# A change to a kernel

A Trainium2 kernel in raw Bass. Each change is traced through the code before it is run; then its result is given, and at the end why.

## The inputs

From the reference program:

~~~python
D_MODEL = 1024
BATCH = 1
SEQ = 128
DEPTH = 2
DEC_BATCH = 1
DEC_SEQ = 256
PAST_LEN = 128
GRID_W = 64
ROPE_BASE = 10000.0
EPS = 1e-6
Q_BLOCK = 128
N_ATTN = (DEPTH + 1) // 2
N_SSD = DEPTH // 2
A_HEADS = 4
A_DQK = 64
A_DV = 2 * A_DQK
A_QK_W = A_HEADS * 2 * A_DQK
A_V_W = A_HEADS * A_DV
B_HEADS = 4
B_NOPE = 128
B_ROPE = 64
B_DQK = B_NOPE + B_ROPE
B_DV = 128
B_Q_LORA = 384
B_KV_LORA = 256
ATTN_SPLITS = (A_QK_W, 2 * A_QK_W, 2 * A_QK_W + A_V_W, 2 * A_QK_W + A_V_W + B_Q_LORA,
               2 * A_QK_W + A_V_W + B_Q_LORA + B_KV_LORA)
ATTN_IN = 2 * A_QK_W + A_V_W + B_Q_LORA + B_KV_LORA + B_ROPE
ATTN_OUT = A_HEADS * A_DV + B_HEADS * B_DV
SSD_DI = 2 * D_MODEL
SSD_P = 64
SSD_H = SSD_DI // SSD_P
SSD_N = 128
SSD_G = 4
SSD_CONV = 3
SSD_CHUNK = 128
SSD_CONV_DIM = SSD_DI + 2 * SSD_G * SSD_N
SSD_IN = SSD_DI + SSD_CONV_DIM + 2 * SSD_H
SSD_SPLITS = (SSD_DI, SSD_DI + SSD_CONV_DIM)
XBC_SPLITS = (SSD_DI, SSD_DI + SSD_G * SSD_N)
N_EXPERTS = 16
TOP_K = 2
~~~

The reference program's inputs, by name, type and shape:

~~~text
x_prompt: float32 [1, 128, 1024]
x_sample: float32 [1, 256, 1024]
cache_a_k: float32 [1, 1, 128, 4, 2, 64]
cache_a_v: float32 [1, 1, 128, 4, 128]
cache_b_ckv: float32 [1, 1, 128, 256]
cache_b_krope: float32 [1, 1, 128, 64]
state_ssd: float32 [1, 1, 2, 32, 64, 128]
c: float32 [1, 1024]
c_ctx: float32 [1024]
mod_w: float32 [2, 1024, 6144]
mod_b: float32 [2, 6144]
norm1_g: float32 [2, 1024]
norm2_g: float32 [2, 1024]
attn_w_in: float32 [1, 1024, 2240]
a_qk_g: float32 [1, 2, 64]
a_lambda: float32 [1, 4, 64]
a_sub_g: float32 [1, 128]
b_qa_g: float32 [1, 384]
b_wq_up: float32 [1, 384, 768]
b_kva_g: float32 [1, 256]
b_wkv_up: float32 [1, 256, 1024]
b_qk_g: float32 [1, 2, 192]
attn_w_out: float32 [1, 1024, 1024]
ssd_w_in: float32 [1, 1024, 5184]
ssd_conv_w: float32 [1, 3, 3072]
ssd_conv_b: float32 [1, 3072]
ssd_dt_bias: float32 [1, 2, 32]
ssd_a_log: float32 [1, 2, 32]
ssd_d: float32 [1, 32]
ssd_norm_g: float32 [1, 2048]
ssd_w_out: float32 [1, 2048, 1024]
router_w: float32 [1024, 16]
router_bias: float32 [16]
moe_w_in: float32 [2, 16, 1024, 512]
moe_w_out: float32 [2, 16, 256, 1024]
shared_w_in: float32 [2, 1024, 512]
shared_w_out: float32 [2, 256, 1024]
~~~

## The kernel

This version passes the check below. Parts that the changes do not touch are left out, as marked.

~~~python
from contextlib import ExitStack
import numpy as np
import concourse.bass as bass
from concourse import mybir
F32 = mybir.dt.float32
F32R = mybir.dt.float32r
ALU = mybir.AluOpType
ACT = mybir.ActivationFunctionType
AX = mybir.AxisListType
P = 128
D = 1024
KC = D // P
# ... lines 13 to 15 left out
TILES = NTOK // P
# ... lines 17 to 28 left out
PAST = slice(128, 256)
# ... lines 30 to 33 left out
SSD_G = 4
XCH = 16
PIECE = 2048
RAW = 3
SPL = 3
JOB_BANKS = 6
# ... lines 40 to 45 stand in the diff
MOD_GROUPS = PIECE // 512
MOD_W = 2 * PIECE // P
D_EXP = 256
PER_GRP = NEXP // NGRP
# ... lines 50 to 54 left out
def expert_order():
    def up(i):
        return [f"u{i}_{part}" for part in range(UP_PARTS)]
    def down(i):
        return [f"d{i}_{part}" for part in range(DOWN_PARTS)]
# ... lines 60 to 66 left out
_VEC = [("c", 16), ("norm_g", 64), ("gq_a", 1), ("gk_a", 1), ("sub_g", 1), ("bqa_g", 3), ("bkva_g", 2),
        ("gq_bn", 1), ("gq_br", 1), ("gk_bn", 1), ("gk_br", 1), ("rbias", 16),
        ("conv_w", 72), ("conv_b", 24), ("ssd_d", 16), ("ssd_g", 16), ("dt_bias", 64), ("a_log", 64),
        ("router", 128)]
_KONST = [("ident", 128), ("ones", 128), ("eps", 1), ("one", 1), ("rank16", 16), ("rank4", 4)]
# ... lines 72 to 101 left out
def plan_jobs():
# ... lines 103 to 106 left out
    for u in range(len(UNITS) + 2):
        if u < len(UNITS):
            names += [f"S{u}_0", f"S{u}_1"] if UNITS[u][0] == "A" else [f"S{u}_0"]
        if turned_at(u) is not None:
            names.append(f"turn{turned_at(u)}")
        if u >= 2:
            names.append(f"W{u - 2}")
        if 0 <= u - SUM_AT < HEADS:
            names.append(f"N_o{u - SUM_AT}")
# ... lines 116 to 136 left out
    for hg in range(2 * SSD_G):
# ... lines 138 to 151 left out
JOB, BANK_OF = plan_jobs()
# ... lines 153 to 193 left out
def build(nc, inp, out):
    ctx = ExitStack()
    with ctx:
# ... lines 197 to 200 left out
            def put(self, name, shape, dt=F32):
                t = nc.alloc_sbuf_tensor_at(name, [P] + shape, dt, offset=self.at)
                self.at += (int(np.prod(shape)) * 4 + 31) // 32 * 32
                assert self.at <= self.end, (name, self.at)
                return t
# ... lines 206 to 288 left out
        xf = mz.put("xf", [XCH, NTOK])
# ... lines 290 to 292 left out
        bc = mz.put("bc", [8, NTOK])
        kssd = mz.put("kssd", [KSSD_W])
        dts_at = mz.at
        dts = mz.put("dts", [8, TILES * 64])
# ... lines 297 to 301 left out
        mk = Map(mz.at)
        s0 = mk.put("s0", [2, 512])
        s1a = mk.put("s1a", [512])
        s1b = nc.alloc_sbuf_tensor_at("s1b", [P, 512], F32, offset=dts_at + TILES * 64 * 4)
# ... lines 306 to 319 stand in the diff
        squares = [sq, sq, msq, ysq]
        bank = [ctx.enter_context(nc.psum_tensor(f"bank{i}", [P, 512], F32)) for i in range(8)]
        acs_dram = nc.dram_tensor("acs_rows", [64, NTOK], F32).ap()
        def sem(name):
            return ctx.enter_context(nc.semaphore(name))
        raw_in = [sem(f"raw_in{i}") for i in range(RAW)]
        hi_done, lo_done, mod_used = sem("hi_done"), sem("lo_done"), sem("mod_used")
        jobs_done = sem("jobs_done")
        bank_taken = [sem(f"bank_taken{i}") for i in range(JOB_BANKS)]
        tables_in, x_in, katt_in, cache_in, kssd_in = (
            sem("tables_in"), sem("x_in"), sem("katt_in"), sem("cache_in"), sem("kssd_in"))
        silc_zero, silc_ready = sem("silc_zero"), sem("silc_ready")
        modrow_ready, mod_turned, mod_ready = sem("modrow_ready"), sem("mod_turned"), sem("mod_ready")
        cos_done = sem("cos_done")
        rstd_ready, xr_ready = sem("rstd_ready"), sem("xr_ready")
        sq_ready, sq_used, h32_ready, hhi_ready, hlo_ready = (
            sem("sq_ready"), sem("sq_used"), sem("h32_ready"), sem("hhi_ready"), sem("hlo_ready"))
        dve_step = sem("dve_step")
        lam_in, lam_prod, lam_exp = sem("lam_in"), sem("lam_prod"), sem("lam_exp")
        asq_ready, rms_ready, roped = sem("asq_ready"), sem("rms_ready"), sem("roped")
        nmax_ready, w_ready = sem("nmax_ready"), sem("w_ready")
        o_done, o_taken, osq_ready, o_normed, ohi_ready, olo_ready = (
            sem("o_done"), sem("o_taken"), sem("osq_ready"), sem("o_normed"), sem("ohi_ready"), sem("olo_ready"))
        rhi_ready, rlo_ready, member_ready, groups_ready, place_ready, kmoe_in = (
            sem("rhi_ready"), sem("rlo_ready"), sem("member_ready"), sem("groups_ready"), sem("place_ready"),
            sem("kmoe_in"))
        hid_hi_ready, hid_lo_ready = sem("hid_hi_ready"), sem("hid_lo_ready")
        class LoopSems:
            def __init__(self, layer):
                def own(name):
                    return sem(f"{name}_{layer}")
# ... lines 351 to 362 left out
        y_zeroed = sem("y_zeroed")
        def block_count(eng):
            return eng.value_load(blk_grp[0:1, BLOCK_COLS:BLOCK_COLS + 1], min_val=MIN_BLOCKS, max_val=MAX_BLOCKS)
        def last_block(eng):
            return eng.value_load(blk_grp[0:1, BLOCK_COLS + 1:BLOCK_COLS + 2], min_val=MIN_BLOCKS - 1,
# ... lines 368 to 381 stand in the diff
        def v(name, i=0, n=None):
            a, b = VEC[name]
            return vec[:, a + i:(a + i + n if n else b)]
        def k(name, i=0, n=None):
            a, b = KONST[name]
            return kon[:, a + i:(a + i + n if n else b)]
# ... lines 388 to 396 left out
        def finished(eng, job):
            eng.wait_ge(jobs_done, job + 1)
        def taken(eng, job):
            b, before = BANK_OF[job]
            eng.wait_ge(bank_taken[b], before + 1)
# ... lines 402 to 408 left out
        def bk(job):
            return bank[BANK_OF[job][0]]
# ... lines 411 to 416 left out
        def _(sp):
# ... lines 418 to 427 left out
            def moe(layer):
# ... lines 429 to 431 left out
                for slot in range(SLOTS):
                    sp.sem_inc(ls.e_lo[slot], 1)
# ... lines 434 to 453 left out
        def _(pool):
            def low_part(q):
                pool.wait_ge(hi_done, q + 1)
                pos = AT[SPLITS[q]]
                pool.tensor_tensor(wlo[:, q % SPL, :], raw[:, pos % RAW, :], whi[:, q % SPL, :].bitcast(F32),
                                   ALU.subtract).then_inc(lo_done, 1)
            def moe(layer):
# ... lines 461 to 465 left out
                with pool.Fori(0, block_count(pool)) as it:
                    for j in range(GRP_UNITS):
                        if by_pool(j):
                            pool.wait_ge(ls.e_hi, it * GRP_UNITS + (j + 1))
                            pool.tensor_tensor(unit(wlo, j), unit(raw, j), unit(whi, j).bitcast(F32),
                                               ALU.subtract).then_inc(ls.e_lo[j % SLOTS], 1)
            nlow = [0]
            def low_to(name):
                while nlow[0] <= SPLIT_NO[name]:
                    low_part(nlow[0])
                    nlow[0] += 1
# ... lines 477 to 482 left out
            low_to("bqc2kr")
            scaled_x(0)
            low_to("va_hi")
            cos2 = ka("cos").unsqueeze(1).to_broadcast([P, 2, NLAT])
            pool.wait_ge(katt_in, 16)
            for i, tgt in enumerate(rope_targets(q_a, k_a, q_br, k_br)):
                finished(pool, JOB[f"rope{i}"])
                pool.tensor_tensor(tgt, tgt, cos2, ALU.mult).then_inc(cos_done, 1)
            low_to("sb0")
            scaled_x(1)
            low_to("sd0")
            moe(0)
# ... lines 495 to 525 stand in the diff
                                   ALU.subtract).then_inc(ylo_ready, 1)
            low_to("sb1")
            scaled_x(3)
            low_to("sd1")
            moe(1)
        @block.scalar
        def _(act):
# ... lines 533 to 550 left out
            def norm(phase, x_jobs):
# ... lines 552 to 559 left out
                took(act.activation(rstd[:, :], bk(n)[:, 0:NTOK], ACT.Sqrt, bias=k("eps"), scale=1.0 / D), n)
# ... lines 561 to 580 left out
            act.activation(lam[:, 2:4], lam[:, 0:2], ACT.Exp).then_inc(lam_exp, 1)
# ... lines 582 to 590 left out
            def b(job, w=NTOK):
                return bk(JOB[job])[:, 0:w]
# ... lines 593 to 652 left out
            for u in range(len(UNITS) + 2):
                if u < len(UNITS):
# ... lines 655 to 659 left out
                    for i in range(2 if kind == "A" else 1):
                        job = JOB[f"S{u}_{i}"]
                        took(act.activation(e_sb[:, u % 2, i, 0:nk], bk(job)[:, 0:nk], ACT.Exp,
                                            bias=stat[:, u % 2, i:i + 1], scale=1.0,
# ... lines 664 to 676 left out
                if 0 <= u - ROOT_AT < HEADS:
# ... lines 678 to 684 left out
                    took(act.activation(ars[:, i % 3, 0:NTOK], bk(n)[:, 0:NTOK], ACT.Sqrt, bias=k("eps"),
                                        scale=1.0 / P), n)
# ... lines 687 to 698 left out
            def moe(layer, x_jobs):
# ... lines 700 to 750 left out
                def result_hi(it):
                    act.wait_ge(ls.e_used[(GRP_UNITS - 1) % SLOTS], it * SLOT_USES + (1 + SLOT_USES))
                    for half in range(2):
                        act.copy(yhi_e[:, bass.ds(it, 1), half * 512:(half + 1) * 512],
                                 bank[Y_BANK + half][:, :].unsqueeze(1)).then_inc(ls.y_hi_ready, 1)
# ... lines 756 to 788 left out
                for slot in range(SLOTS):
                    act.sem_inc(ls.e_used[slot], 1)
# ... lines 791 to 812 left out
            took(act.copy(acsT[0:64, :], bk(n)[0:64, 0:NTOK]), n)
            act.activation(dts[:, 7, 0:64], v("a_log"), ACT.Exp).then_inc(dt_exp, 1)
            def conv_in(job, i):
# ... lines 816 to 818 left out
                act.copy(cv[:, i % 2, 1:1 + NPROMPT], bk(job)[:, 0:NPROMPT])
                took(act.copy(cv[:, i % 2, 2 + NPROMPT:2 + NTOK], bk(job)[:, NPROMPT:NTOK]), job)
            def conv_silu(i, dst, c):
                act.wait_ge(conv_ready, i + 1)
                bias = v("conv_b", c, 1)
                act.activation(dst[:, 0:NPROMPT], ct[:, i % 2, 0:NPROMPT], ACT.Silu, bias=bias)
                act.activation(dst[:, NPROMPT:NTOK], ct[:, i % 2, NPROMPT + 1:NTOK + 1], ACT.Silu,
                               bias=bias).then_inc(conv_out, 1)
            act.wait_ge(pads_ready, 1)
            chunk = [(JOB[f"bc{i}"], bc[:, i, :], XCH + i) for i in range(8)]
            chunk += [(JOB[f"xs{i}"], xf[:, i, :], i) for i in range(XCH)]
# ... lines 830 to 835 left out
            act.activation(dts[:, 2, :], dts[:, 1, :], ACT.Exp, scale=-1.0).then_inc(dt_exp, 1)
            act.wait_ge(dt_biased, 2)
            act.activation(dts[:, 5, :], dts[:, 3, :], ACT.Ln).then_inc(dt_ln, 1)
# ... lines 839 to 847 left out
            act.activation(dts[:, 6, :], bk(n)[:, 192:384], ACT.Exp)
            took(act.copy(dts[:, 5, :], bk(n)[:, 0:192]), n)
            n = JOB["cs1"]
            finished(act, n)
            took(act.activation(dts[:, 3, :], bk(n)[:, 0:192], ACT.Exp), n)
            conv_step(4)
            conv_step(5)
            split_to("xsw0")
            n = JOB["csT"]
            finished(act, n)
# ... lines 858 to 863 stand in the diff
                split_to(f"xsw{i + 1}" if i < 7 else "zw0")
                conv_step(8 + 2 * i)
                conv_step(9 + 2 * i)
            conv_step(24)
            for i in range(8):
                split_to(f"zw{i + 1}" if i < 7 else "sow0")
                for c in (2 * i, 2 * i + 1):
                    n = JOB[f"z{c}"]
                    finished(act, n)
                    took(act.activation(z[:, c, :], bk(n)[:, 0:NTOK], ACT.Silu), n)
# ... lines 874 to 886 stand in the diff
                    act.wait_ge(s0_decayed, 2 * (hg - 1))
                act.dma_start(s0[:, hg % 2, :].rearrange("p (r c) -> p r c", r=2),
                              inp["s0T"][:, :, hg * 256:(hg + 1) * 256]).then_inc(s0_in[hg % 2], 16)
            act.wait_ge(acs_out, 16)
# ... lines 891 to 893 left out
            fetch_rows(1)
            def turned_out(hg):
                if hg % 2 == 0:
                    n = JOB[f"bt{hg // 2}"]
# ... lines 898 to 926 stand in the diff
                        out_of(f"st{hg}_0", (pf[:, :], bk(JOB[f"st{hg}_0"])[:, 0:512]))
                        taken(act, JOB[f"st{hg}_0"])
                        for dr in range(2):
                            act.dma_start(out["new_s"][:, dr, hg * 256:(hg + 1) * 256],
                                          pf[:, dr * 256:(dr + 1) * 256]).then_inc(pf_out, 16)
                    if t == 1 and hg + 1 < 2 * SSD_G:
                        turned_out(hg + 1)
                        fetch_state(hg + 1)
            act.wait_ge(y_ready, 2 * SSD_G * TILES)
            def group_squares(g):
                for c in range(4 * g, 4 * g + 4):
# ... lines 938 to 941 left out
                    act.activation(ysq[:, c % 2, :], xf[:, c, :], ACT.Square).then_inc(ysq_ready, 1)
            group_squares(0)
            for g in range(SSD_G):
# ... lines 945 to 948 left out
                took(act.activation(yrs[:, g % 2, :], bk(n)[:, 0:NTOK], ACT.Sqrt, bias=k("eps"), scale=1.0 / 512), n)
                if g + 1 < SSD_G:
                    group_squares(g + 1)
                for c in range(4 * g, 4 * g + 4):
                    act.wait_ge(yn_ready, c + 1)
                    act.copy(yhi[:, c, :], xf[:, c, :]).then_inc(yhi_ready, 1)
            for i in range(3, KC):
                split_to(f"sow{i}")
            split_to("sa1")
            act.wait_ge(pf_out, 32 * 2 * SSD_G)
            moe(1, JOB["so0"])
        @block.vector
        def _(dve):
# ... lines 962 to 967 left out
            def add_mod(layer, s):
                in_core = (layer, s) in CORE_SETS
                job = JOB[f"turn{CORE_SETS.index((layer, s))}"] if in_core else None
                from_bank = bk(job) if in_core else bank[TURN_BANK]
# ... lines 972 to 980 left out
            def gains(phase):
                layer, which = divmod(phase, 2)
# ... lines 983 to 991 left out
            def norm(phase):
                layer, which = divmod(phase, 2)
                for kc in range(KC + 1):
                    if kc < KC:
# ... lines 996 to 998 left out
                        for cls, (a, e) in enumerate(CLASSES):
# ... lines 1000 to 1003 left out
                    if kc >= 1:
                        dve.wait_ge(hhi_ready, KC * phase + kc)
                        dve.tensor_tensor(hlo[:, kc - 1, :], normed(phase, kc - 1), hhi[:, kc - 1, :].bitcast(F32),
                                          ALU.subtract).then_inc(hlo_ready, 1)
# ... lines 1008 to 1119 left out
            def out_lo(h):
                dve.wait_ge(ohi_ready, h + 1)
                dve.tensor_tensor(hlo[:, h, :], o_sb[:, h, :], hhi[:, h, :].bitcast(F32), ALU.subtract).then_inc(
# ... lines 1123 to 1125 left out
            for u in range(len(UNITS) + 1):
# ... lines 1127 to 1137 left out
                if u >= 1:
# ... lines 1139 to 1142 left out
                    st = stat[:, w % 2, :]
# ... lines 1144 to 1149 left out
                    if kind == "A":
# ... lines 1151 to 1155 left out
                        dve.scalar_tensor_tensor(w_sb[:, w % 2, 0:nk], e_sb[:, w % 2, 0, 0:nk], st[:, 4:5],
                                                 e_sb[:, w % 2, 1, 0:nk], ALU.mult, ALU.subtract).then_inc(w_ready, 1)
# ... lines 1158 to 1275 left out
            def moe(layer):
# ... lines 1277 to 1279 left out
                dve.tensor_tensor(rlo[:, :, :], v("router").rearrange("p (k e) -> p k e", e=NEXP),
                                  rhi[:, :, :].bitcast(F32), ALU.subtract).then_inc(rlo_ready, 1)
# ... lines 1282 to 1289 left out
                for c in range(2):
                    dve.wait_ge(hid_hi_ready, 2 * layer + c + 1)
                    dve.tensor_tensor(hidlo[:, c, :], p2[:, c, :], hidhi[:, c, :].bitcast(F32),
                                      ALU.subtract).then_inc(hid_lo_ready, 1)
# ... lines 1294 to 1305 left out
                def low_e(it, j):
                    if not by_pool(j):
                        dve.wait_ge(ls.e_hi, it * GRP_UNITS + (j + 1))
                        dve.tensor_tensor(unit(wlo, j), unit(raw, j), unit(whi, j).bitcast(F32),
                                          ALU.subtract).then_inc(ls.e_lo[j % SLOTS], 1)
# ... lines 1311 to 1315 left out
                def turned_lo(it, i):
                    dve.wait_ge(ls.ht_hi_ready, it * PER_GRP + (i + 1))
                    dve.tensor_tensor(ht_lo[:, i % 2, :, :], bank[T_BANK + i % 2][:, 0:2 * P].rearrange(
                        "p (c t) -> p c t", c=2), ht_hi[:, i % 2, :, :].bitcast(F32), ALU.subtract).then_inc(
                        ls.ht_lo_ready, 1)
                def result_lo(it):
                    for half in range(2):
                        part = (slice(None), bass.ds(it, 1), slice(half * 512, (half + 1) * 512))
                        dve.wait_ge(ls.y_hi_ready, it * 2 + (half + 1))
                        dve.tensor_tensor(ylo_e[part], bank[Y_BANK + half][:, :].unsqueeze(1), yhi_e[part].bitcast(F32),
                                          ALU.subtract).then_inc(ls.y_lo_ready, 1)
                def one_block(it, last):
                    dve.tensor_copy(gate_now[:, :].unsqueeze(1), gates[:, bass.ds(it, 1), :]).then_inc(ls.gate_ready, 1)
# ... lines 1329 to 1371 left out
                for kc in range(KC):
                    residual(JOB[f"comb{layer}_{kc}"], layer, 5, kc)
# ... lines 1374 to 1389 left out
            took(dve.tensor_tensor(dts[:, 0, :].rearrange("p (t d) -> p t d", t=TILES),
                                   bk(n)[:, 0:192].rearrange("p (t d) -> p t d", t=TILES),
                                   v("dt_bias").unsqueeze(1).to_broadcast([P, TILES, 64]), ALU.add), n)
            taken(dve, n)
            dve.scalar_tensor_tensor(dts[:, 1, :], dts[:, 0, :], -1.0, dts[:, 0, :], ALU.mult, ALU.max).then_inc(
                dt_biased, 1)
            dve.wait_ge(dt_exp, 2)
            dve.tensor_scalar(dts[:, 3, :], dts[:, 2, :], 1.0, None, ALU.add).then_inc(dt_biased, 1)
            dve.wait_ge(dt_biased, 2)
            step(dve.tensor_scalar(dts[:, 4, :], dts[:, 3, :], -1.0, None, ALU.add))
            settle()
            step(dve.tensor_scalar(dts[:, 1, :], dts[:, 4, :], 0.0, None, ALU.is_equal))
            settle()
            step(dve.tensor_tensor(dts[:, 4, :], dts[:, 4, :], dts[:, 1, :], ALU.add))
            settle()
            step(dve.reciprocal(dts[:, 4, :], dts[:, 4, :]))
            dve.wait_ge(dt_ln, 1)
            step(dve.tensor_tensor(dts[:, 5, :], dts[:, 5, :], dts[:, 1, :], ALU.add))
            settle()
            step(dve.tensor_tensor(dts[:, 5, :], dts[:, 5, :], dts[:, 4, :], ALU.mult))
            settle()
            step(dve.tensor_tensor(dts[:, 5, :], dts[:, 5, :], dts[:, 2, :], ALU.mult))
            settle()
            step(dve.scalar_tensor_tensor(dts[:, 0, :], dts[:, 0, :], 0.0, dts[:, 5, :], ALU.max, ALU.add))
            settle()
            step(dve.tensor_scalar(dts[:, 7, 0:64], dts[:, 7, 0:64], -1.0, None, ALU.mult))
            settle()
            dve.tensor_tensor(dts[:, 1, :].rearrange("p (t d) -> p t d", t=TILES),
                              dts[:, 0, :].rearrange("p (t d) -> p t d", t=TILES),
                              dts[:, 7, 0:64].unsqueeze(1).to_broadcast([P, TILES, 64]), ALU.mult).then_inc(dt_ready, 1)
            def conv(i):
                job, c = (JOB[f"bc{i}"], XCH + i) if i < 8 else (JOB[f"xs{i - 8}"], i - 8)
                taken(dve, job)
                if i >= 2:
                    dve.wait_ge(conv_out, i - 1)
                w = NTOK + 1
                t = ct[:, i % 2, 0:w]
                step(dve.tensor_scalar(t, cv[:, i % 2, 0:w], v("conv_w", c, 1), None, ALU.mult))
                settle()
                step(dve.scalar_tensor_tensor(t, cv[:, i % 2, 1:1 + w], v("conv_w", 24 + c, 1), t, ALU.mult, ALU.add))
                settle()
                dve.scalar_tensor_tensor(t, cv[:, i % 2, 2:2 + w], v("conv_w", 48 + c, 1), t, ALU.mult,
                                         ALU.add).then_inc(conv_ready, 1)
            for i in range(4):
# ... lines 1434 to 1454 stand in the diff
                n = JOB[f"cb{g}"]
                finished(dve, n)
                if g:
                    dve.wait_ge(seg_masked, 12 * g)
                c3 = bk(n)[:, 0:NTOK].rearrange("p (t l) -> p t l", t=TILES)
                dve.tensor_tensor(cbm[:, 0, :, :], c3, ks("upto").unsqueeze(1).to_broadcast([P, TILES, P]), ALU.mult)
                took(dve.tensor_tensor(cbm[:, 1, :, :], c3, ks("since").unsqueeze(1).to_broadcast([P, TILES, P]),
                                       ALU.mult), n)
                taken(dve, n)
            def next_state(hg):
                dve.wait_ge(s0_in[hg % 2], 16 * (hg // 2 + 1))
                for dr, t in ((0, 1), (1, 2)):
                    h = dr * 32 + 4 * hg
                    dve.tensor_tensor(
                        s1[hg % 2][:, dr * 256:(dr + 1) * 256].rearrange("p (h d) -> p h d", h=4),
                        s0[:, hg % 2, dr * 256:(dr + 1) * 256].rearrange("p (h d) -> p h d", h=4),
                        dec3[:, t, h:h + 4].unsqueeze(2).to_broadcast([P, 4, 64]), ALU.mult).then_inc(s0_decayed, 1)
                n = JOB[f"st{hg}_1"]
# ... lines 1473 to 1517 stand in the diff
                    next_state(hg)
            gated(2 * SSD_G - 1, TILES - 1)
            for g in range(SSD_G):
# ... lines 1521 to 1524 left out
                for c in range(4 * g, 4 * g + 4):
                    dve.scalar_tensor_tensor(xf[:, c, :], xf[:, c, :], v("ssd_g", c, 1), r, ALU.mult,
# ... lines 1527 to 1531 left out
        def _(pe):
            def opened(job):
# ... lines 1534 to 1536 left out
                return bk(job)
# ... lines 1538 to 1543 left out
            def mod_piece(name):
# ... lines 1545 to 1552 left out
                for grp in range(MOD_GROUPS):
                    ins = pe.matmul(bank[MOD_BANK][32 * grp:32 * grp + 32, :], silc[:, m_, :],
                                    raw[:, pos % RAW, grp * 512:(grp + 1) * 512], start=m_ == 0, stop=m_ == KC - 1,
                                    skip_group_check=True)
                ins.then_inc(mod_used, 1)
            def turn_mod(layer, s):
# ... lines 1559 to 1563 left out
                for q in range(4):
                    ins = pe.transpose(dst[:, q * P:(q + 1) * P], modrow[:, q * P:(q + 1) * P], k("ident"))
# ... lines 1566 to 1573 left out
            def pair(name, jobs, rhi_, rlo_, kcs=KC, as_normed=False):
# ... lines 1575 to 1577 left out
                for c, job in enumerate(jobs):
# ... lines 1579 to 1585 left out
            def group(job, width, parts):
                dst = opened(JOB[job])[:, 0:width]
                for i, (lhs, rhs) in enumerate(parts):
# ... lines 1589 to 1872 left out
            for t in range(TILES):
                ins = pe.transpose(dst[:, t * 64:(t + 1) * 64], acsT[0:64, t * P:(t + 1) * P], k("ident")[0:64, 0:64])
# ... lines 1875 to 1878 left out
            dta = dts[:, 1, :].rearrange("p (t d) -> p t d", t=TILES)
            n = JOB["cs0"]
            dst = opened(n)[:, 0:384].rearrange("p (w t d) -> p w t d", w=2, t=TILES)
            for dr, name in enumerate(("upto", "since")):
                r = slice(32 * dr, 32 * dr + 32)
# ... lines 1884 to 1887 left out
            for dr in range(2):
                r = slice(32 * dr, 32 * dr + 32)
# ... lines 1890 to 1895 left out
            for t in range(TILES):
                ins = pe.transpose(dst[0:64, t * P:(t + 1) * P], dts[:, 5, t * 64:(t + 1) * 64], k("ident"))
# ... lines 1898 to 1903 left out
            pe.wait_ge(conv_out, 24)
            def turned(hg):
                if hg % 2 == 0:
                    g = hg // 2
                    dst = opened(JOB[f"bt{g}"])
                    for t in range(TILES):
                        ins = pe.transpose(dst[:, t * P:(t + 1) * P], bc[:, g, t * P:(t + 1) * P], k("ident"))
                    ins.then_inc(jobs_done, 1)
                    dst = opened(JOB[f"cb{g}"])
                    for t in range(TILES):
                        ts = slice(t * P, (t + 1) * P)
                        ins = pe.matmul(dst[:, ts], bc[:, g, ts], bc[:, 4 + g, ts], start=True, stop=True)
                    ins.then_inc(jobs_done, 1)
                for j, tiles in enumerate(((0, 1), (2,))):
                    dst = opened(JOB[f"xt{hg}_{j}"])
                    for a, t in enumerate(tiles):
                        for c in range(2):
                            ins = pe.transpose(dst[:, (2 * a + c) * P:(2 * a + c + 1) * P],
                                               xf[:, 2 * hg + c, t * P:(t + 1) * P], k("ident"))
                    ins.then_inc(jobs_done, 1)
            def states(hg):
                taken(pe, JOB[f"bt{hg // 2}"])
                pe.wait_ge(xw_ready, 4 * hg + 4)
                for j in range(2):
                    dst = opened(JOB[f"st{hg}_{j}"])
                    for a in range(2):
                        t = 0 if j == 0 else 1 + a
                        ins = pe.matmul(dst[:, a * 256:(a + 1) * 256], btok[:, t, :], xw[:, 2 * j + a, :],
                                        start=True, stop=True)
                    ins.then_inc(jobs_done, 1)
# ... lines 1934 to 1941 stand in the diff
                    taken(pe, JOB[f"st{hg}_1"])
                for c in range(2):
                    terms = []
# ... lines 1945 to 1951 stand in the diff
                            first_chunk = (t == 1) if dr == 0 else (t == 2)
                            st = s0[:, hg % 2, :] if first_chunk else s1[hg % 2][:, :]
# ... lines 1954 to 1963 stand in the diff
            for hg in range(2 * SSD_G):
                outputs(hg, 0)
                if hg + 1 < 2 * SSD_G:
                    turned(hg + 1)
                outputs(hg, 1)
                outputs(hg, 2)
                if hg + 1 < 2 * SSD_G:
# ... lines 1971 to 1979 left out
            def out_parts(i):
                wh = piece(whi, f"sow{i}").rearrange("p (k f) -> p k f", k=XCH)
                wl = piece(wlo, f"sow{i}").rearrange("p (k f) -> p k f", k=XCH)
                return wh, wl
            def out_chunks(jobs, g):
                for kc in range(4 * g, 4 * g + 4):
                    pe.wait_ge(ylo_ready, kc + 1)
                    for i in jobs:
                        wh, wl = out_parts(i)
                        ins = mm3(bk(JOB[f"so{i}"])[:, 0:NTOK], wh[:, kc, :], wl[:, kc, :], yhi[:, kc, :],
# ... lines 1990 to 1994 left out
            for i in range(SPL):
                split_in(f"sow{i}")
                opened(JOB[f"so{i}"])
            for g in range(SSD_G):
                out_chunks(range(SPL), g)
                if g + 2 < SSD_G:
                    group_sum(g + 2)
            for i in range(SPL, KC):
                split_in(f"sow{i}")
                opened(JOB[f"so{i}"])
                for g in range(SSD_G):
# ... lines 2006 to 2055 left out
def lay_experts(a):
    out = np.empty((DEPTH, NGRP, GRP_UNITS, P, UNIT), np.float32)
    for layer in range(DEPTH):
        for g in range(NGRP):
            for j, name in enumerate(EXPERT_ORDER):
                e, part = g * PER_GRP + int(name[1]), int(name[3])
# ... lines 2062 to 2145 left out
~~~

## The check

Each version is built for the chip and then run in the instruction-level simulator with its race detector on. The run must end, and the outputs must be finite and agree with the reference within bounds. A version can fail by a data race, a semaphore race, a deadlock, NaN or inf, wrong values, a read of memory that it has not written, or a refusal by the build. The simulator fills memory that was never written with NaN and refuses most reads of bytes that still belong to an earlier tile.

## Change 1, to the kernel above

~~~diff
--- before.py
+++ after.py
@@ -40,6 +40,8 @@
 CORE_BANKS = 5
 O_BANK = 5
 MOD_BANK = 7
+ROWS = 4
+TINY, HUGE = 1e-36, 3e38
 TURN_BANK = 6
 MOD_SETS = 6 * D // PIECE
 MOD_PIECES = KC
@@ -306,14 +308,13 @@
         s1 = (s1a, s1b)
         pf = mk.put("pf", [512])
         xw = mk.put("xw", [4, 256])
-        rowb = mk.put("rowb", [2, 2, 512])
+        cbm = mk.put("cbm", [2, TILES, P])
+        dskip = mk.put("dskip", [2, 2, P])
         seg = mk.put("seg", [2, 2, 512])
         mh = Map(low, free)
-        ce = mh.put("ce", [2, 2, 512])
+        rowb = mh.put("rowb", [ROWS, 2, 512])
         xtok = mh.put("xtok", [2, TILES, 256])
         btok = mh.put("btok", [TILES, P])
-        cbm = mh.put("cbm", [2, TILES, P])
-        xdt = mh.put("xdt", [2, 2, 256])
         mg = Map(low, free)
         ysq = mg.put("ysq", [2, NTOK])
         yrs = mg.put("yrs", [2, NTOK])
@@ -368,14 +369,15 @@
                                   max_val=MAX_BLOCKS - 1)
         dt_biased, dt_exp, dt_ln, dt_ready, acs_out, rowb_in = (
             sem("dt_biased"), sem("dt_exp"), sem("dt_ln"), sem("dt_ready"), sem("acs_out"),
-            [sem("rowb_in0"), sem("rowb_in1")])
+            [sem(f"rowb_in{i}") for i in range(ROWS)])
         pads_ready, conv_ready, conv_out = sem("pads_ready"), sem("conv_ready"), sem("conv_out")
         wdt_ready, xw_ready, cb_ready, s0_in, s0_decayed, s1_ready, pf_out = (
             sem("wdt_ready"), sem("xw_ready"), sem("cb_ready"), [sem("s0_in0"), sem("s0_in1")], sem("s0_decayed"), sem("s1_ready"),
             sem("pf_out"))
-        seg_ready, seg_exp, seg_masked, row_exp, ce_ready, xdt_ready, y_ready = (
-            sem("seg_ready"), sem("seg_exp"), sem("seg_masked"), sem("row_exp"), sem("ce_ready"),
-            sem("xdt_ready"), sem("y_ready"))
+        seg_exp, seg_masked, row_exp, ce_ready, dskip_ready, y_ready = (
+            sem("seg_exp"), sem("seg_masked"), sem("row_exp"), sem("ce_ready"),
+            sem("dskip_ready"), sem("y_ready"))
+        dt_floor, dt_log, bias_ready = sem("dt_floor"), sem("dt_log"), sem("bias_ready")
         ysq_ready, ysq_used, yn_ready, yhi_ready, ylo_ready = (
             sem("ysq_ready"), sem("ysq_used"), sem("yn_ready"), sem("yhi_ready"), sem("ylo_ready"))
         stores = sem("stores")
@@ -495,31 +497,45 @@
             low_to("bc23")
             scaled_x(2)
             low_to("zw7")
-            dt3 = dts[:, 0, :].rearrange("p (t d) -> p t d", t=TILES)
+            wdt3 = dts[:, 4, :].rearrange("p (t d) -> p t d", t=TILES)
+            def weighted_x(hg):
+                taken(pool, JOB[f"xt{hg}_1"])
+                if hg:
+                    finished(pool, JOB[f"st{hg - 1}_1"])
+                for i, (t, dr) in enumerate(((0, 0), (0, 1), (1, 0), (2, 1))):
+                    h = dr * 32 + 4 * hg
+                    pool.tensor_tensor(
+                        xw[:, i, :].rearrange("p (h d) -> p h d", h=4),
+                        xtok[:, hg % 2, t, :].rearrange("p (h d) -> p h d", h=4),
+                        wdt3[:, t, h:h + 4].unsqueeze(2).to_broadcast([P, 4, 64]), ALU.mult).then_inc(xw_ready, 1)
+            def skip_weights(hg):
+                if hg >= 2:
+                    finished(pool, JOB[f"y{hg - 2}_2"])
+                for c in range(2):
+                    pool.tensor_tensor(dskip[:, hg % 2, c, :], k("ident"),
+                                       v("ssd_d", 2 * hg + c, 1).to_broadcast([P, P]), ALU.mult).then_inc(
+                        dskip_ready, 1)
             pool.wait_ge(wdt_ready, 1)
+            pool.wait_ge(conv_out, 24)
+            skip_weights(0)
+            skip_weights(1)
+            weighted_x(0)
             for hg in range(2 * SSD_G):
-                for t in range(TILES):
+                for t in range(1, TILES):
                     n = TILES * hg + t
-                    if t == 0:
-                        taken(pool, JOB[f"xt{hg}_1"])
-                    if n >= 2:
-                        finished(pool, JOB[f"y{(n - 2) // TILES}_{(n - 2) % TILES}"])
                     for dr in range(2):
-                        h = dr * 32 + 4 * hg
+                        i = (hg * 2 + t - 1) * 2 + dr
+                        pool.wait_ge(row_exp, i + 1)
+                        e4 = rowb[:, n % ROWS, dr, :].rearrange("p (h l) -> p h l", h=4)
                         pool.tensor_tensor(
-                            xdt[:, n % 2, dr, :].rearrange("p (h d) -> p h d", h=4),
-                            xtok[:, hg % 2, t, :].rearrange("p (h d) -> p h d", h=4),
-                            dt3[:, t, h:h + 4].unsqueeze(2).to_broadcast([P, 4, 64]), ALU.mult).then_inc(xdt_ready, 1)
-                    if t == 0 and hg % 2 == 0 and hg:
-                        low_to(f"sow{hg // 2 - 1}")
-                    if t:
-                        for dr in range(2):
-                            i = (hg * 2 + t - 1) * 2 + dr
-                            pool.wait_ge(row_exp, i + 1)
-                            e4 = ce[:, n % 2, dr, :].rearrange("p (h l) -> p h l", h=4)
-                            pool.tensor_tensor(
-                                e4, e4, bc[:, 4 + hg // 2, t * P:(t + 1) * P].unsqueeze(1).to_broadcast([P, 4, P]),
-                                ALU.mult).then_inc(ce_ready, 1)
+                            e4, e4, bc[:, 4 + hg // 2, t * P:(t + 1) * P].unsqueeze(1).to_broadcast([P, 4, P]),
+                            ALU.mult).then_inc(ce_ready, 1)
+                    if t == 1 and hg >= 1 and hg + 1 < 2 * SSD_G:
+                        skip_weights(hg + 1)
+                if hg + 1 < 2 * SSD_G:
+                    weighted_x(hg + 1)
+                if hg % 2 == 1 and hg + 1 < 2 * SSD_G:
+                    low_to(f"sow{hg // 2}")
             for c in range(XCH):
                 pool.wait_ge(yhi_ready, c + 1)
                 pool.tensor_tensor(ylo[:, c, :], xf[:, c, :], yhi[:, c, :].bitcast(F32),
@@ -858,6 +874,8 @@
             took(act.copy(acsT[0:64, :], bk(n)[0:64, 0:NTOK]), n)
             taken(act, n)
             act.dma_start(acs_dram, acsT[0:64, :]).then_inc(acs_out, 16)
+            act.wait_ge(dt_floor, 1)
+            act.activation(dts[:, 2, :], dts[:, 2, :], ACT.Ln).then_inc(dt_log, 1)
             conv_step(6)
             conv_step(7)
             for i in range(8):
@@ -874,13 +892,11 @@
             split_to("sow2")
             def fetch_rows(n):
                 hg, t = n // TILES, n % TILES
-                if n >= 2:
-                    act.wait_ge(seg_ready, 2 * (n - 1))
                 for dr in range(2):
                     h = dr * 32 + 4 * hg
-                    act.dma_start(rowb[:, n % 2, dr, :].rearrange("p (h l) -> p h l", h=4),
+                    act.dma_start(rowb[:, n % ROWS, dr, :].rearrange("p (h l) -> p h l", h=4),
                                   acs_dram[h:h + 4, t * P:(t + 1) * P].partition_broadcast(P)).then_inc(
-                        rowb_in[n % 2], 16)
+                        rowb_in[n % ROWS], 16)
             def fetch_state(hg):
                 if hg >= 2:
                     finished(act, JOB[f"y{hg - 2}_2"])
@@ -898,29 +914,32 @@
                     out_of(f"bt{hg // 2}", (btok[:, :, :], bk(n)[:, 0:NTOK].rearrange("p (t n) -> p t n", t=TILES)))
                 if hg >= 2:
                     act.wait_ge(xw_ready, 4 * (hg - 1))
-                    act.wait_ge(xdt_ready, 2 * TILES * (hg - 1))
+                    finished(act, JOB[f"y{hg - 2}_2"])
                 out_of(f"xt{hg}_0", (xtok[:, hg % 2, 0:2, :],
                                      bk(JOB[f"xt{hg}_0"])[:, 0:512].rearrange("p (t c) -> p t c", t=2)))
                 out_of(f"xt{hg}_1", (xtok[:, hg % 2, 2, :], bk(JOB[f"xt{hg}_1"])[:, 0:256]))
-            nexp = 0
+            bias3 = dts[:, 2, :].rearrange("p (t d) -> p t d", t=TILES)
             turned_out(0)
+            act.wait_ge(bias_ready, 1)
             for hg in range(2 * SSD_G):
                 for t in range(TILES):
                     n = TILES * hg + t
-                    if t:
-                        act.wait_ge(rowb_in[n % 2], 32 * (n // 2 + 1))
-                        if n >= 2:
-                            finished(act, JOB[f"y{(n - 2) // TILES}_{(n - 2) % TILES}"])
-                        for dr in range(2):
-                            act.activation(ce[:, n % 2, dr, :], rowb[:, n % 2, dr, :], ACT.Exp).then_inc(row_exp, 1)
-                            nexp += 1
-                    for dr in range(2):
-                        act.wait_ge(seg_ready, 2 * n + dr + 1)
-                        act.activation(seg[:, n % 2, dr, :], seg[:, n % 2, dr, :], ACT.Exp).then_inc(seg_exp, 1)
-                    if t:
-                        act.wait_ge(row_exp, nexp)
+                    if n >= 2:
+                        finished(act, JOB[f"y{(n - 2) // TILES}_{(n - 2) % TILES}"])
                     if n + 2 < 6 * SSD_G:
                         fetch_rows(n + 2)
+                    act.wait_ge(rowb_in[n % ROWS], 32 * (n // ROWS + 1))
+                    for dr in range(2):
+                        for i in range(4):
+                            h = dr * 32 + 4 * hg + i
+                            ins = act.activation(seg[:, n % 2, dr, i * P:(i + 1) * P],
+                                                 rowb[:, n % ROWS, dr, i * P:(i + 1) * P], ACT.Exp,
+                                                 bias=bias3[:, t, h:h + 1], scale=1.0)
+                        ins.then_inc(seg_exp, 1)
+                    if t:
+                        for dr in range(2):
+                            act.activation(rowb[:, n % ROWS, dr, :], rowb[:, n % ROWS, dr, :], ACT.Exp).then_inc(
+                                row_exp, 1)
                     if t == 0:
                         if hg:
                             act.wait_ge(pf_out, 32 * hg)
@@ -1434,21 +1453,23 @@
                 conv(i)
             taken(dve, JOB["cs1"])
             dve.tensor_tensor(dts[:, 4, :], dts[:, 3, :], dts[:, 0, :], ALU.mult).then_inc(wdt_ready, 1)
-            for i in range(4, 24):
+            dve.tensor_scalar(dts[:, 2, :], dts[:, 0, :], TINY, None, ALU.max).then_inc(dt_floor, 1)
+            for i in range(4, 12):
+                conv(i)
+            dve.wait_ge(dt_log, 1)
+            dve.tensor_tensor(dts[:, 2, :], dts[:, 2, :], dts[:, 5, :], ALU.subtract).then_inc(bias_ready, 1)
+            for i in range(12, 24):
                 conv(i)
             def gated(hg, t):
                 n = JOB[f"y{hg}_{t}"]
                 ts = slice(t * P, (t + 1) * P)
                 finished(dve, n)
-                for c in range(2):
-                    ins = dve.scalar_tensor_tensor(xf[:, 2 * hg + c, ts], xf[:, 2 * hg + c, ts],
-                                                   v("ssd_d", 2 * hg + c, 1), bk(n)[:, c * P:(c + 1) * P],
-                                                   ALU.mult, ALU.add)
+                both = slice(2 * hg, 2 * hg + 2)
+                ins = dve.tensor_tensor(xf[:, both, ts], bk(n)[:, 0:2 * P].rearrange("p (c l) -> p c l", c=2),
+                                        z[:, both, ts], ALU.mult)
                 took(ins, n)
                 taken(dve, n)
-                both = slice(2 * hg, 2 * hg + 2)
-                dve.tensor_tensor(xf[:, both, ts], xf[:, both, ts], z[:, both, ts], ALU.mult).then_inc(y_ready, 1)
-            acs3 = dts[:, 5, :].rearrange("p (t d) -> p t d", t=TILES)
+                dve.sem_inc(y_ready, 1)
             dec3 = dts[:, 6, :].rearrange("p (t d) -> p t d", t=TILES)
             dve.wait_ge(kssd_in, 32)
             def masked_cb(g):
@@ -1473,45 +1494,16 @@
                 finished(dve, n)
                 dve.wait_ge(s0_decayed, 2 * (hg + 1))
                 took(dve.tensor_tensor(s1[hg % 2][:, :], s1[hg % 2][:, :], bk(n)[:, 0:512], ALU.add), n)
-            def segments(n):
-                hg, t = divmod(n, TILES)
-                dve.wait_ge(rowb_in[n % 2], 32 * (n // 2 + 1))
-                if n >= 2:
-                    finished(dve, JOB[f"y{(n - 2) // TILES}_{(n - 2) % TILES}"])
-                for dr in range(2):
-                    for i in range(4):
-                        h = dr * 32 + 4 * hg + i
-                        ins = dve.tensor_scalar(seg[:, n % 2, dr, i * P:(i + 1) * P],
-                                                rowb[:, n % 2, dr, i * P:(i + 1) * P],
-                                                acs3[:, t, h:h + 1], 0.0, ALU.subtract, ALU.min)
-                    ins.then_inc(seg_ready, 1)
-            def weighted_x(hg):
-                taken(dve, JOB[f"xt{hg}_1"])
-                if hg:
-                    finished(dve, JOB[f"st{hg - 1}_1"])
-                for i, (t, dr) in enumerate(((0, 0), (0, 1), (1, 0), (2, 1))):
-                    h = dr * 32 + 4 * hg
-                    dve.tensor_tensor(
-                        xw[:, i, :].rearrange("p (h d) -> p h d", h=4),
-                        xtok[:, hg % 2, t, :].rearrange("p (h d) -> p h d", h=4),
-                        wdt3[:, t, h:h + 4].unsqueeze(2).to_broadcast([P, 4, 64]), ALU.mult).then_inc(xw_ready, 1)
-            wdt3 = dts[:, 4, :].rearrange("p (t d) -> p t d", t=TILES)
-            weighted_x(0)
             masked_cb(0)
-            segments(0)
             for n in range(TILES * 2 * SSD_G):
                 hg, t = divmod(n, TILES)
                 for dr in range(2):
                     dve.wait_ge(seg_exp, 2 * n + dr + 1)
                     s4 = seg[:, n % 2, dr, :].rearrange("p (h l) -> p h l", h=4)
-                    dve.tensor_tensor(s4, s4, cbm[:, dr, t, :].unsqueeze(1).to_broadcast([P, 4, P]),
-                                      ALU.mult).then_inc(seg_masked, 1)
+                    dve.scalar_tensor_tensor(s4, s4, HUGE, cbm[:, dr, t, :].unsqueeze(1).to_broadcast([P, 4, P]),
+                                             ALU.min, ALU.mult).then_inc(seg_masked, 1)
                 if n % 6 == 5 and hg + 1 < 2 * SSD_G:
                     masked_cb(n // 6 + 1)
-                if n + 1 < TILES * 2 * SSD_G:
-                    segments(n + 1)
-                if t == 2 and hg + 1 < 2 * SSD_G:
-                    weighted_x(hg + 1)
                 if n:
                     gated((n - 1) // TILES, (n - 1) % TILES)
                 if t == 0:
@@ -1934,8 +1926,12 @@
             def outputs(hg, t):
                 n = TILES * hg + t
                 dst = opened(JOB[f"y{hg}_{t}"])
+                taken(pe, JOB[f"xt{hg}_1"])
+                pe.wait_ge(dskip_ready, 2 * hg + 2)
+                for c in range(2):
+                    pe.matmul(dst[:, c * P:(c + 1) * P], dskip[:, hg % 2, c, :],
+                              xf[:, 2 * hg + c, t * P:(t + 1) * P], start=True, stop=False, skip_group_check=True)
                 pe.wait_ge(seg_masked, 2 * n + 2)
-                pe.wait_ge(xdt_ready, 2 * n + 2)
                 if t:
                     pe.wait_ge(ce_ready, 4 * hg + 2 * t)
                     pe.wait_ge(s0_in[hg % 2], 16 * (hg // 2 + 1))
@@ -1945,7 +1941,7 @@
                     for dr in range(2):
                         for p_ in range(2):
                             i = 2 * c + p_
-                            terms.append((p_, xdt[:, n % 2, dr, i * 64:(i + 1) * 64],
+                            terms.append((p_, xtok[:, hg % 2, t, i * 64:(i + 1) * 64],
                                           seg[:, n % 2, dr, i * P:(i + 1) * P]))
                     if t:
                         for dr in range(2):
@@ -1954,10 +1950,10 @@
                             for p_ in range(2):
                                 i = 2 * c + p_
                                 o = dr * 256 + i * 64
-                                terms.append((p_, st[:, o:o + 64], ce[:, n % 2, dr, i * P:(i + 1) * P]))
+                                terms.append((p_, st[:, o:o + 64], rowb[:, n % ROWS, dr, i * P:(i + 1) * P]))
                     for j, (p_, lhs, rhs) in enumerate(terms):
                         ins = pe.matmul(dst[64 * p_:64 * p_ + 64, c * P:(c + 1) * P], lhs, rhs,
-                                        start=j < 2, stop=j >= len(terms) - 2, skip_group_check=True)
+                                        start=False, stop=j >= len(terms) - 2, skip_group_check=True)
                 ins.then_inc(jobs_done, 1)
             turned(0)
             states(0)
~~~

### Trace

1. The diff, in order.
- Constants: `ROWS = 4`, `TINY, HUGE = 1e-36, 3e38`.
- Maps: `rowb` moves from `mk` to `mh` with four slots. `ce` and `xdt` go, `cbm` moves to `mk`, and `dskip` [2,2,128] is new.
- Semaphores: `rowb_in` becomes four. `seg_ready` and `xdt_ready` go. `dskip_ready`, `dt_floor`, `dt_log` and `bias_ready` are new.
- Pool: `weighted_x` arrives from DVE, `skip_weights` is new, the C product now runs in place in `rowb`, and `low_to` moves.
- ACT: `Ln` of `dts` slot 2, `fetch_rows` without its wait, `xtok` reuse guarded by y, and `seg` made straight by Exp with a bias.
- DVE: floor, bias, a shorter `gated` with `sem_inc`, `segments` removed, and a min/multiply mask.
- PE: `outputs` starts with two `dskip` matmuls into the y bank. Every later term has `start=False`, with `xtok` and `rowb` as operands.

2. Space. `mh` was 8+6+1.5+3+4 = 22.5 KiB and is now 16+6+1.5 = 23.5 KiB. `mk` loses 8 KiB and gains 3+2. The limits `low` and `free` are in left-out lines, so the total cannot be formed. Growth is 1 KiB in one map.

3. `dts` slot 2: who writes it before the Ln? DVE writes `max(dts0, TINY)` and increments `dt_floor`. ACT waits for 1, runs Ln in place and increments `dt_log`. DVE waits for that before subtracting slot 5. Slot 5 was copied by ACT from cs0, before ACT's wait on csT. csT is PE's transpose of slot 5, so that copy has landed. `bias_ready` gates ACT before its first use. The old contents of slot 2 were last read by DVE in the softplus, earlier in its queue, and `dt_ready` and the settles follow. Closed.

4. Can `dt_floor` and `dt_log` form a cycle? DVE issues the floor after conv(0..3) and cs1 taken, and ACT's cs1 Exp precedes csT. ACT then goes on to conv_step(6). DVE waits for `dt_log` only after conv(11), by which time ACT needs nothing beyond the floor to issue Ln. No cycle.

5. `rowb` slots. Trip n=0 fetches n=2 and trip n=1 fetches n=3, into fresh slots. Trip n=2 first waits for y of n=0, then fetches n=4 into slot 0. y0 finished implies `seg_masked`, hence `seg_exp`, hence that ACT has read slot 0. For t>0 it also implies PE's reads of the slot. A middle trip, n=13, fetches n=15 into slot 3, last used by n=11, whose y is awaited. Last, n=21 fetches 23. The wait `32 * (n // ROWS + 1)` at n=5 wants 64 on `rowb_in[1]`: n=1 gave 32 and n=5 gives 32. Closed by `finished(act, ...)`.

6. In-place `rowb` on ACT: the four seg Exps read the slot, then `row_exp` overwrites it. The read comes first in ACT's program, with no wait between. Pool waits for `row_exp >= i+1`, with i = 0,1 for n=1, 2,3 for n=2 and 4,5 for n=4. ACT produces two per t>0, which matches. PE waits for `ce_ready >= 4*hg+2*t`: hg=0, t=1 wants 2, and hg=7, t=2 wants 32, of 32 made. The counts close.

7. `seg`: ACT overwrites slot n%2 after y(n-2) finishes, and DVE masks after `seg_exp >= 2n+dr+1`. Exp may overflow where the mask is zero. `ALU.min` with 3e38 makes that finite, and the product with a zero in `cbm` is 0. On kept entries the exponent is a decay plus ln dt. So the mask produces no NaN.

8. `xtok` is now read by PE in y. `taken(pe, JOB[f"xt{hg}_1"])` covers its ACT copy, and xt{hg}_0 was copied earlier in the same FIFO. Reuse at hg waits for y{hg-2}_2 and for `xw_ready >= 4*(hg-1)`. Pool reads `xtok` of hg-2 in xw entries up to 4*(hg-1). Closed.

9. Pool order for cycles: within hg it takes n=3hg+1, then 3hg+2, then `weighted_x(hg+1)`. That needs xt{hg+1}_1, from PE's `turned(hg+1)` after outputs(hg,0), and ACT's copy after t=1. st{hg}_1 is already issued. `skip_weights(2)` at hg=1, t=1 waits for y0_2, and outputs(2,0) comes later. `low_to("sow0")` at hg=1 needs splits ACT did before the loop. No cycle.

10. `gated`: `took` puts the bank increment on the multiply, `taken(dve, n)` waits for it, and `dve.sem_inc(y_ready, 1)` follows that wait. Total 24 = `2 * SSD_G * TILES`. The write hits only tile t of `xf` after y{hg}_{t} finished, and so after the skip matmul and transposes read it. Closed.

11. `dskip` values: ident times a per-partition D gives a diagonal, and diag.T @ xf is D·x, the term `gated` formerly added. Pool writes both c, and PE waits for 2*hg+2. The operands are SBUF, legal for Pool.

12. Do the skip sums survive in the bank? The lines are, for c in 0 and 1, `pe.matmul(dst[:, c * P:(c + 1) * P], dskip[:, hg % 2, c, :], ..., start=True, stop=False, skip_group_check=True)`. Both outputs lie in the one 2 KiB bank of y{hg}_{t}, on all four quadrants. The Trainium skill's PSUM page says a first matmul clears the written-bits of the whole bank on the quadrants it writes, and not the data.
- After c=0: columns 0..127 hold D·x of chunk 2hg, bits set.
- After c=1: all bits of the bank are cleared, then columns 128..255 are set. Columns 0..127 keep data with clear bits.
- First term of c=0, p_=0: `start=False` into partitions 0..63, columns 0..127. The bits are clear, so it overwrites. The p_=1 term does the same on partitions 64..127.
- Later c=0 terms add to that overwritten value, and c=1 terms add properly.
So the skip term of chunk 2hg is lost in every y job, t=0..2, hg=0..7.

13. Did the earlier form have this hazard? There `start=j < 2` opened c=1 only after all c=0 terms were summed, so clearing the bits of columns 0..127 hurt nothing. The two p_ openings lie in different quadrant pairs. The new order opens both chunks before either accumulates, so the protection is gone. `skip_group_check=True` means the group check does not speak up.

14. Size: all even channel chunks (eight of sixteen) lose D·x, a term of full activation size, before the gate by z. The following normalization carries it to the layer output. The values stay finite.

15. Ranking. Step 12 is certain on every schedule and gives finite wrong numbers. Steps 3 to 11 closed, but for the overwrite on ACT in step 6, which has no wait before it. The left-out map bounds are another open point, with 1 KiB growth. The forecast is a run that ends with outputs off the reference, because the second skip matmul's `start=True` wipes the bits of the first.

Verdict before the run: it gives wrong values (chance of passing: 7 in 100).

### Result

The version produced NaN or inf.

~~~text
NonfiniteError: dt.float32@rowb_134_set+640:[[4096, 128], [1, 128]]_acted has 1776 nonfinite elements, 10.83984375%
~~~

## Trying a fix

The message names a read of `rowb`, 4096 elements per partition: +640 is slot 0, `dr` 1, head 1, width 128, so it is a `seg` Exp. 1776 of 16384 elements is no whole tile; infinities in the masked corner fit. The removed `segments` clamped `row - acs` at 0 before Exp. The new Exp with `bias3` takes the raw difference, and `ALU.min` with `HUGE` comes after the check refused the result, where step 7 thought it harmless. A repair must clamp before Exp and leave ln dt outside the clamp, since dt may exceed 1. On ACT, Relu(acs - row), then Exp(ln dt - that) does so without returning `segments` to DVE. Step 12's lost skip sum is mended too: each chunk opens just before its terms.

~~~diff
--- before.py
+++ after.py
@@ -378,5 +378,5 @@
             sem("seg_exp"), sem("seg_masked"), sem("row_exp"), sem("ce_ready"),
             sem("dskip_ready"), sem("y_ready"))
-        dt_floor, dt_log, bias_ready = sem("dt_floor"), sem("dt_log"), sem("bias_ready")
+        dt_floor, dt_log, seg_clamped = sem("dt_floor"), sem("dt_log"), sem("seg_clamped")
         ysq_ready, ysq_used, yn_ready, yhi_ready, ylo_ready = (
             sem("ysq_ready"), sem("ysq_used"), sem("yn_ready"), sem("yhi_ready"), sem("ylo_ready"))
@@ -919,7 +919,8 @@
                                      bk(JOB[f"xt{hg}_0"])[:, 0:512].rearrange("p (t c) -> p t c", t=2)))
                 out_of(f"xt{hg}_1", (xtok[:, hg % 2, 2, :], bk(JOB[f"xt{hg}_1"])[:, 0:256]))
-            bias3 = dts[:, 2, :].rearrange("p (t d) -> p t d", t=TILES)
+            logdt3 = dts[:, 2, :].rearrange("p (t d) -> p t d", t=TILES)
+            acs3 = dts[:, 5, :].rearrange("p (t d) -> p t d", t=TILES)
             turned_out(0)
-            act.wait_ge(bias_ready, 1)
+            act.wait_ge(dt_log, 1)
             for hg in range(2 * SSD_G):
                 for t in range(TILES):
@@ -934,6 +935,14 @@
                             h = dr * 32 + 4 * hg + i
                             ins = act.activation(seg[:, n % 2, dr, i * P:(i + 1) * P],
-                                                 rowb[:, n % ROWS, dr, i * P:(i + 1) * P], ACT.Exp,
-                                                 bias=bias3[:, t, h:h + 1], scale=1.0)
+                                                 rowb[:, n % ROWS, dr, i * P:(i + 1) * P], ACT.Relu,
+                                                 bias=acs3[:, t, h:h + 1], scale=-1.0)
+                        ins.then_inc(seg_clamped, 1)
+                    for dr in range(2):
+                        act.wait_ge(seg_clamped, 2 * n + dr + 1)
+                        for i in range(4):
+                            h = dr * 32 + 4 * hg + i
+                            ins = act.activation(seg[:, n % 2, dr, i * P:(i + 1) * P],
+                                                 seg[:, n % 2, dr, i * P:(i + 1) * P], ACT.Exp,
+                                                 bias=logdt3[:, t, h:h + 1], scale=-1.0)
                         ins.then_inc(seg_exp, 1)
                     if t:
@@ -1455,9 +1464,5 @@
             dve.tensor_tensor(dts[:, 4, :], dts[:, 3, :], dts[:, 0, :], ALU.mult).then_inc(wdt_ready, 1)
             dve.tensor_scalar(dts[:, 2, :], dts[:, 0, :], TINY, None, ALU.max).then_inc(dt_floor, 1)
-            for i in range(4, 12):
-                conv(i)
-            dve.wait_ge(dt_log, 1)
-            dve.tensor_tensor(dts[:, 2, :], dts[:, 2, :], dts[:, 5, :], ALU.subtract).then_inc(bias_ready, 1)
-            for i in range(12, 24):
+            for i in range(4, 24):
                 conv(i)
             def gated(hg, t):
@@ -1929,7 +1934,4 @@
                 taken(pe, JOB[f"xt{hg}_1"])
                 pe.wait_ge(dskip_ready, 2 * hg + 2)
-                for c in range(2):
-                    pe.matmul(dst[:, c * P:(c + 1) * P], dskip[:, hg % 2, c, :],
-                              xf[:, 2 * hg + c, t * P:(t + 1) * P], start=True, stop=False, skip_group_check=True)
                 pe.wait_ge(seg_masked, 2 * n + 2)
                 if t:
@@ -1938,4 +1940,6 @@
                     taken(pe, JOB[f"st{hg}_1"])
                 for c in range(2):
+                    pe.matmul(dst[:, c * P:(c + 1) * P], dskip[:, hg % 2, c, :],
+                              xf[:, 2 * hg + c, t * P:(t + 1) * P], start=True, stop=False, skip_group_check=True)
                     terms = []
                     for dr in range(2):
~~~

Relu yields at least 0, so Exp never exceeds about dt, and kept entries retain the old decay times dt. `seg_clamped` takes over the place of `bias_ready` and rises by two per tile, so `2 * n + dr + 1` is reached; ACT waits only on its own earlier work. Opening chunk 1 after chunk 0 is summed spares the sums. The risks are the moved maps, whose earlier users stand in left-out lines, and a race that the early stop hid. Chance of passing: 77 in 100.

The patched version failed with a data race.

~~~text
RaceCondition: Single-core race (core 0)
READ(dts_121) without proper synchronization with prior op WRITE(s1b_128) which is DVE instruction #686, but this READ is only synchronized with DVE instructions through #680.
Prior Instruction I-4961 : DVE TensorTensor out=[dt.float32@s1b_128_set+256:[[512, 128], [1, 256]]] in=[dt.float32@s0_126_set+768:[[1024, 128], [1, 256]], dt.float32@dts_121_set+1316:[[1536, 128], [1, 4], [0, 64]]] op=AluOpType.mult  update:S[s0_decayed]++1
Current Instruction I-2556 : ACT Activation wait:S[seg_clamped]>=9 out=[dt.float32@seg_133_set:[[2048, 128], [1, 128]]] in=[dt.float32@seg_133_set:[[2048, 128], [1, 128]], dt.float32@dts_121_set+452:[[1536, 128], [1, 1]], -1, 0] func=ActivationFunctionType.Exp 
~~~

### A second try, on top of the first

The first fault is gone, since the run reaches head group 1; another that it hid shows. `seg_clamped>=9` places the ACT Exp at n=4, `dr` 0. Its bias `dts`+452 is slot 2 (2*192 = 384) plus 68: t=1, h=4. `s1b` starts 768 bytes into `dts`, so its 512 floats cover `dts` elements 192 to 703: slots 1, 2 and part of 3. The DVE product into `s1b`+256, scaled by `dts`+1316 (slot 6, t=2, h=36), is `next_state(1)`, and it replaces the bias while ACT needs it. The change set this off by keeping the bias in slot 2 through the loop. A repair needs a slot outside `s1b`. Slot 0 lies before it, and its printed readers are over once `dt_floor` rises, so Ln writes there; a wait would not preserve the bytes.

~~~diff
--- before.py
+++ after.py
@@ -876,5 +876,5 @@
             act.dma_start(acs_dram, acsT[0:64, :]).then_inc(acs_out, 16)
             act.wait_ge(dt_floor, 1)
-            act.activation(dts[:, 2, :], dts[:, 2, :], ACT.Ln).then_inc(dt_log, 1)
+            act.activation(dts[:, 0, :], dts[:, 2, :], ACT.Ln).then_inc(dt_log, 1)
             conv_step(6)
             conv_step(7)
@@ -919,5 +919,5 @@
                                      bk(JOB[f"xt{hg}_0"])[:, 0:512].rearrange("p (t c) -> p t c", t=2)))
                 out_of(f"xt{hg}_1", (xtok[:, hg % 2, 2, :], bk(JOB[f"xt{hg}_1"])[:, 0:256]))
-            logdt3 = dts[:, 2, :].rearrange("p (t d) -> p t d", t=TILES)
+            logdt3 = dts[:, 0, :].rearrange("p (t d) -> p t d", t=TILES)
             acs3 = dts[:, 5, :].rearrange("p (t d) -> p t d", t=TILES)
             turned_out(0)
~~~

Slot 0 spans elements 0 to 191, before `s1b`. Its last printed readers, the `wdt_ready` product and the floor, precede `dt_floor`, which Ln awaits. Ln's read of slot 2 precedes every `seg_exp`, on which DVE waits before `next_state(1)`. Slots 4 to 7 lie past 703. What stays open is a left-out reader of slot 0, another overlap of the moved maps, or a later race, since the run stopped in group 1 of 8. Chance of passing: 77 in 100.

The patched version passed the check.

The run confirms the clamp before Exp and slot 0 for ln dt, though not on a chip. It does not prove that the skip matmuls had to be reordered, since no run kept their old order with the other faults mended. The patch cures the overflow and the overwritten bias. It gives up making `seg` in one ACT step, and neither skip matmul can now go ahead of the wait on `seg_masked`. `ALU.min` with `HUGE` is now superfluous and could go. The first try's "must" is too strict: a finite bound on the whole exponent before Exp, above every ln dt and below the overflow, would also serve, since the mask zeroes the entries that it changes.

## Why change 1 failed

The check fails on an activation's own nonfinite result, so a later mask cannot excuse it; the message shows that rule. Before the change, `segments` kept the exponent at or below 0 with `ALU.subtract, ALU.min` against 0.0.

The second rule is that bytes shared by offset can hold one live value at a time. The unchanged printed lines kept nothing live in `dts` slot 2 once `s1b` was in use.

On a chip, an inf here would become 3e38 and then 0 under the mask, so this fault alone looks harmless by the code. Not run on a chip.

The trace in hindsight. Step 7 went wrong. It wrote "Exp may overflow where the mask is zero" and closed on "makes that finite", as though only the masked product counted. The removed clamp showed what had kept the exponent safe.

Step 3 was also false to close. It looked at the waits on slot 2 up to ACT's first use, and not at what else lies on those bytes during the loop. The line that places `s1b` at `dts_at + TILES * 64 * 4` was printed, and the run of the first patch showed the overwrite as a race.

Step 12's cleared skip sum stands by the Trainium skill's PSUM page, but the version stopped on inf first, and both tries already carried the new order. Step 14's "The values stay finite" and step 15's "Steps 3 to 11 closed" rest on steps 3 and 7, so the forecast of a run that ends with finite wrong outputs was false.

To carry over. When a clamp moves from before an exponential to after it, check the exponent over the masked entries too, since the checker inspects the exponential's own output. When a scratch slot gets a longer life, check every tensor that is placed on any of its bytes.
